# A change to a kernel

A Trainium2 kernel in raw Bass. Each change is traced through the code before it is run; then its result is given, and at the end why.

## The inputs

From the reference program:

~~~python
D_MODEL = 1024
BATCH = 1
SEQ = 1024
DEPTH = 2
DEC_BATCH = 8
DEC_SEQ = 16
PAST_LEN = 128
CHUNK = 64
Q_BLOCK = 128
N_MIXERS = 2
N_MLA = (DEPTH + 1) // 2
N_SB = DEPTH // 2
MLA_HEADS = 8
MLA_NOPE = 128
MLA_ROPE = 64
MLA_V = 128
MLA_Q_LORA = 512
MLA_KV_LORA = 256
MLA_IN = MLA_Q_LORA + MLA_KV_LORA + MLA_ROPE
ROPE_THETA = 10000.0
SB_HEADS = 16
SB_HEAD_DIM = 64
SB_WIDTH = SB_HEADS * SB_HEAD_DIM
D_FF = 4 * D_MODEL
EPS = 1e-6
kernel_name = 'hybrid_mla_stickbreaking_streaming_step'
_drawn_inputs = setup_inputs
def setup_inputs(seed: int = 0) -> dict:
    key = jax.random.key(seed)
    ks = jax.random.split(key, 24)
    f32 = jnp.float32
    def w(k, shape, fan_in):
        return jax.random.normal(k, shape, f32) * (fan_in ** -0.5)
    def gain(k, shape):
        return 1.0 + 0.1 * jax.random.normal(k, shape, f32)
    return {
        'x_prompt': jax.random.normal(ks[0], (BATCH, SEQ, D_MODEL), f32),
        'x_sample': jax.random.normal(ks[1], (DEC_BATCH, DEC_SEQ, D_MODEL), f32),
        'cache_mla_ckv': jax.random.normal(ks[2], (N_MLA, DEC_BATCH, PAST_LEN, MLA_KV_LORA), f32),
        'cache_mla_krope': jax.random.normal(ks[3], (N_MLA, DEC_BATCH, PAST_LEN, MLA_ROPE), f32),
        'cache_sb_k': jax.random.normal(ks[4], (N_SB, DEC_BATCH, PAST_LEN, SB_HEADS, SB_HEAD_DIM), f32),
        'cache_sb_v': jax.random.normal(ks[5], (N_SB, DEC_BATCH, PAST_LEN, SB_HEADS, SB_HEAD_DIM), f32),
        'norm_mix': gain(ks[6], (DEPTH, D_MODEL)),
        'norm_mlp': gain(ks[7], (DEPTH, D_MODEL)),
        'norm_final': gain(ks[8], (D_MODEL,)),
        'mla_w_in': w(ks[9], (N_MLA, D_MODEL, MLA_IN), D_MODEL),
        'mla_g_q': gain(ks[10], (N_MLA, MLA_Q_LORA)),
        'mla_w_qb': w(ks[11], (N_MLA, MLA_Q_LORA, MLA_HEADS * (MLA_NOPE + MLA_ROPE)), MLA_Q_LORA),
        'mla_g_kv': gain(ks[12], (N_MLA, MLA_KV_LORA)),
        'mla_w_kvb': w(ks[13], (N_MLA, MLA_KV_LORA, MLA_HEADS * (MLA_NOPE + MLA_V)), MLA_KV_LORA),
        'mla_w_o': w(ks[14], (N_MLA, MLA_HEADS * MLA_V, D_MODEL), MLA_HEADS * MLA_V),
        'sb_w_in': w(ks[15], (N_SB, D_MODEL, 3 * SB_WIDTH), D_MODEL),
        'sb_w_o': w(ks[16], (N_SB, SB_WIDTH, D_MODEL), SB_WIDTH),
        'mlp_w_up': w(ks[17], (DEPTH, D_MODEL, D_FF), D_MODEL),
        'mlp_w_down': w(ks[18], (DEPTH, D_FF, D_MODEL), D_FF),
    }
def setup_inputs(seed=0):
    import zlib
    import numpy as np
    out = dict(_drawn_inputs(seed))
    spreads = {}
    factors = {'mla_g_q': 3.319}
    for name, (base, spread) in spreads.items():
        noise = np.random.default_rng([zlib.crc32(name.encode()), seed]).standard_normal(out[name].shape)
        drawn = base * np.exp(spread * noise) if base else spread * noise
        out[name] = __import__('jax').numpy.asarray(drawn.astype(out[name].dtype))
    for name, factor in factors.items():
        out[name] = (out[name] * factor).astype(out[name].dtype)
    return out
~~~

## The kernel

This version passes the check below. Parts that the changes do not touch are left out, as marked.

~~~python
from contextlib import ExitStack
import numpy as np
import concourse.bass as bass
from concourse import mybir
F32 = mybir.dt.float32
F32R = mybir.dt.float32r
BF16 = mybir.dt.bfloat16
ACT = mybir.ActivationFunctionType
ALU = mybir.AluOpType
AX = mybir.AxisListType
P = 128
D_MODEL = 1024
KT = D_MODEL // P
SEQ = 1024
DEC_BATCH, DEC_SEQ, PAST = 8, 16, 128
NPT = SEQ // P
NT = NPT + 1
TOK = NT * P
HEADS, NOPE, ROPE, VDIM = 8, 128, 64, 128
Q_LORA, KV_LORA = 512, 256
QT, CT = Q_LORA // P, KV_LORA // P
MLA_IN = Q_LORA + KV_LORA + ROPE
SB_HEADS, SB_DIM = 16, 64
D_FF = 4 * D_MODEL
EPS = 1e-6
# ... lines 26 to 31 left out
GQ = 2 * P
def semaphores(nc, names):
    return {n: nc.alloc_semaphore(n) for n in names.split()}
def f32(ap):
    return ap.bitcast(F32)
def product(pe, out, w, m, start, stop):
    pe.matmul(out, w[0], m[0], start=start, stop=False)
    pe.matmul(out, w[0], m[1], start=False, stop=False)
    return pe.matmul(out, w[1], m[0], start=False, stop=stop)
def swap_halves(ap, heads):
    return ap.rearrange("p (h i c) -> p h i c", h=heads, i=2)[:, :, ::-1, :]
class Signal:
    def __init__(self, nc, name, credit=0):
        self.sem, self.credit = nc.alloc_semaphore(name), credit
    def start(self, engine):
        engine.sem_inc(self.sem, self.credit)
    def wait(self, engine, count):
        engine.wait_ge(self.sem, count + self.credit)
def mla_input_stage(nc, io, scratch):
    with nc.cleanup_on_exit(), ExitStack() as ctx:
        def sb(name, shape, dt=F32):
            return ctx.enter_context(nc.sbuf_tensor(name, shape, dt))
        x_in = [sb(f"a_x{u}", [P, D_MODEL]) for u in range(2)]
        square_junk = sb("a_junk", [P, D_MODEL])
        xn = sb("a_xn", [P, D_MODEL])
# ... lines 57 to 61 left out
        h_t = [[sb(f"a_h{u}{s}", [P, KT, P], F32R) for s in "hl"] for u in range(2)]
        w_in = sb("a_winh", [P, KT, MLA_IN], F32R)
# ... lines 64 to 67 left out
        w_in = [w_in, sb("a_winl", [P, KT, MLA_IN], F32R)]
# ... lines 69 to 80 left out
        rs = sb("a_rs", [P, NT, 3])
        half = sb("a_half", [P, 1])
        bank = ctx.enter_context(nc.psum_tensor("a_ps", [P, 8, 512], F32))
# ... lines 84 to 90 left out
        ident = io["ident"]
# ... lines 92 to 95 left out
        w_lo = [s["a_w_lo_pool"], s["a_w_lo_dve"]]
# ... lines 97 to 99 left out
        block = ctx.enter_context(nc.Block())
# ... lines 101 to 185 left out
            def weights_hi(n):
                act.wait_ge(w_arrived[n], 16)
                raw, hi, _ = pieces[n]
                act.copy(hi, raw).then_inc(s["a_w_hi"], 1)
# ... lines 190 to 230 left out
            def weights_rest(n):
                pool.wait_ge(s["a_w_hi"], n + 1)
                raw, hi, lo = pieces[n]
                pool.tensor_tensor(lo, raw, f32(hi), ALU.subtract).then_inc(w_lo[0], 1)
# ... lines 235 to 288 left out
            def weights_rest(n):
                dve.wait_ge(s["a_w_hi"], n + 1)
                raw, hi, lo = pieces[n]
                dve.tensor_tensor(lo, raw, f32(hi), ALU.subtract).then_inc(w_lo[1], 1)
# ... lines 293 to 406 left out
    first = P if keys == 640 else 0
    chunks, at = [], first
# ... lines 409 to 419 left out
STEPS = 2 * NPT
# ... lines 421 to 428 left out
        def sb(name, shape, dt=F32):
            return ctx.enter_context(nc.sbuf_tensor(name, shape, dt))
        wq_raw = sb("b_wq_raw", [P, QT, 2, NOPE])
        wkv_raw = sb("b_wkv_raw", [P, CT, 2, NOPE + VDIM])
        wq = [sb(f"b_wq{s}", [P, QT, 2, NOPE], F32R) for s in "hl"]
        wkv = [sb(f"b_wkv{s}", [P, CT, 2, NOPE + VDIM], F32R) for s in "hl"]
        qn = [sb(f"b_qn{s}", [P, 2, TOK], F32R) for s in "hl"]
        kn = [sb(f"b_kn{s}", [P, 2, SEQ], F32R) for s in "hl"]
        v = [sb(f"b_v{s}", [P, NPT, 2 * VDIM], F32R) for s in "hl"]
        qr = sb("b_qr", [P, 2, SEQ], F32R)
        prob = [sb(f"b_p{u}", [P, SEQ]) for u in range(3)]
        pt = [[sb(f"b_pt{u}{s}", [P, NPT, GQ], F32R) for s in "hl"] for u in range(2)]
        o_st = [sb(f"b_o{u}", [P, GQ]) for u in range(2)]
        stat = sb("b_stat", [P, STEPS, 4])
        bank = ctx.enter_context(nc.psum_tensor("b_ps", [P, 8, 512], F32))
        score = [bank[:, 2 * u:2 * u + 2, :].rearrange("p b c -> p (b c)") for u in range(2)]
        cqT, ckvT, krT, ident = io["cqT"], io["ckvT"], io["krT"], io["ident"]
        def signal(name, credit=0):
            return Signal(nc, name, credit)
        wq_in, wkv_in, qr_in = signal("b_wq_in"), signal("b_wkv_in"), signal("b_qr_in")
        w_hi, w_lo = signal("b_w_hi"), signal("b_w_lo")
# ... lines 450 to 455 left out
        recip, normed = signal("b_recip"), signal("b_normed")
# ... lines 457 to 466 left out
        block = ctx.enter_context(nc.Block())
# ... lines 468 to 490 left out
            def body(i, more_weights, more_pairs):
                for g in range(GROUPS - 1):
                    store(i, g)
                if more_weights:
                    w_lo.wait(sp, 2 * (i + 2))
                    load_weights(i + 2)
                if more_pairs:
                    s_done.wait(sp, STEPS * (i + 1))
                    load_rotary(i + 1)
                store(i, GROUPS - 1)
# ... lines 501 to 510 left out
            def weights_hi(i):
                wq_in.wait(act, 32 * (i + 1))
                act.copy(wq[0][:], wq_raw[:]).then_inc(w_hi.sem, 1)
                wkv_in.wait(act, 16 * (i + 1))
                act.copy(wkv[0][:], wkv_raw[:]).then_inc(w_hi.sem, 1)
# ... lines 516 to 578 left out
            def weights_lo(i):
                w_hi.wait(dve, 2 * i + 1)
                dve.tensor_tensor(wq[1][:], wq_raw[:], f32(wq[0][:]), ALU.subtract).then_inc(w_lo.sem, 1)
                w_hi.wait(dve, 2 * i + 2)
                dve.tensor_tensor(wkv[1][:], wkv_raw[:], f32(wkv[0][:]), ALU.subtract).then_inc(w_lo.sem, 1)
# ... lines 584 to 726 left out
def mla_sample_stage(nc, io, scratch):
    assert (PAST + DEC_SEQ - 1) // CHUNK <= PAST // CHUNK
    with nc.cleanup_on_exit(), ExitStack() as ctx:
        def sb(name, shape, dt=F32):
            return ctx.enter_context(nc.sbuf_tensor(name, shape, dt))
        def signal(name, credit=0):
            return Signal(nc, name, credit)
# ... lines 734 to 746 left out
        stat = sb("c_stat", [P, DEC_BATCH, 4])
        bank = ctx.enter_context(nc.psum_tensor("c_ps", [P, 8, 512], F32))
        q_smp, ckvT, krT, ident = io["q_smp"], io["ckvT"], io["krT"], io["ident"]
        SMP = slice(SEQ, TOK)
        w_in, cache_in, qr_loaded, qr_ready = (signal(f"c_{n}") for n in ("w", "cache", "qrl", "qrr"))
# ... lines 752 to 754 left out
        recip, normed, t_done, t_out = (signal(f"c_{n}") for n in ("rc", "nd", "t", "to"))
        pv_done, lat_out, o_done, o_out, stored = (signal(f"c_{n}") for n in ("pv", "lo", "o", "oo", "st"))
        block = ctx.enter_context(nc.Block())
        @block.sync
        def _(sp):
            sp.dma_start(w_kvb[:].rearrange("p k h c -> p k (h c)"),
                         io["mla_w_kvb"][0].rearrange("(k p) n -> p k n", p=P)).then_inc(w_in.sem, 16)
            sp.dma_start(qr_in[:], scratch["qr"][:, :, SMP].rearrange("h p c -> p h c")).then_inc(
                qr_loaded.sem, 16)
            for dst, src in ((cache_c[:], io["cache_mla_ckv"][0].rearrange("b s c -> s b c")),
                             (cache_r[:, :, 0, :], io["cache_mla_krope"][0].rearrange("b s c -> s b c")),
                             (cache_r[:, :, 1, :], io["cache_mla_krope"][0].rearrange("b s c -> s b c")),
                             (new_c[:], io["new_s_ckv"][0].rearrange("b s c -> s b c"))):
                sp.dma_start(dst, src).then_inc(cache_in.sem, 16)
            o_out.wait(sp, 2)
            sp.dma_start(scratch["oT"][:, :, SMP].rearrange("h p c -> p h c"), o_all[:]).then_inc(
                stored.sem, 16)
            stored.wait(sp, 16)
# ... lines 773 to 907 left out
class NormToFeatures:
    def __init__(self, nc, ctx, name, x, gain, xn, junk, h_t, bank, ident):
        self.x, self.gain, self.xn, self.junk, self.h_t, self.bank = x, gain, xn, junk, h_t, bank
        self.ident = ident
        self.stat = ctx.enter_context(nc.sbuf_tensor(f"{name}_stat", [P, NT, 3], F32))
        self.half = ctx.enter_context(nc.sbuf_tensor(f"{name}_half", [P, 1], F32))
        self.squared, self.mean, self.rs, self.normed, self.turned, self.hi, self.lo, self.half_set = (
            Signal(nc, f"{name}_{n}") for n in ("sq", "mean", "rs", "xn", "xt", "hi", "lo", "half"))
    def act_squares(self, act, t):
        if t >= 1:
            self.squared.wait(act, t)
        act.activation(self.junk[:], self.x[:, t, :], ACT.Square,
                       accum_out=self.stat[:, t, 0:1]).then_inc(self.squared.sem, 1)
    def pool_start(self, pool):
        pool.memset(self.half[:], -0.5).then_inc(self.half_set.sem, 1)
        self.half_set.wait(pool, 1)
    def pool_inverse_rms(self, pool, t):
        self.squared.wait(pool, t + 1)
        pool.tensor_scalar(self.stat[:, t, 1:2], self.stat[:, t, 0:1], 1.0 / D_MODEL, EPS,
                           ALU.mult, ALU.add).then_inc(self.mean.sem, 1)
# ... lines 928 to 936 stand in the diff
    def pe_transposes(self, pe, t):
        self.normed.wait(pe, t + 1)
        for b in range(2):
            if t >= 2:
                self.lo.wait(pe, 2 * (t - 2) + b + 1)
            for c in range(4):
                k = 4 * b + c
                last = pe.transpose(self.bank[:, 2 * (t % 2) + b, c * P:(c + 1) * P],
                                    self.xn[t % 2][:, k * P:(k + 1) * P], self.ident[:])
            last.then_inc(self.turned.sem, 1)
    def _bank(self, t, b):
        return self.bank[:, 2 * (t % 2) + b, :].rearrange("p (k c) -> p k c", k=4)
    def act_hi(self, act, t):
        for b in range(2):
            self.turned.wait(act, 2 * t + b + 1)
            act.copy(self.h_t[0][:, 4 * b:4 * b + 4, t * P:(t + 1) * P], self._bank(t, b)).then_inc(
                self.hi.sem, 1)
    def dve_lo(self, dve, t):
        for b in range(2):
# ... lines 956 to 962 stand in the diff
    HALVES = 2
    DOWN = NT * HALVES
    O_PIECES = ((0, 1), (1, 3), (3, 6), (6, 9))
    x = io["x"]
    with nc.cleanup_on_exit(), ExitStack() as ctx:
        name = f"m{layer}"
        def sb(n, shape, dt=F32, stack=ctx):
            return stack.enter_context(nc.sbuf_tensor(f"{name}_{n}", shape, dt))
        def signal(n, credit=0):
            return Signal(nc, f"{name}_{n}", credit)
        def split(n, shape, stack=ctx):
            hi = sb(f"{n}h", shape, F32R, stack)
# ... lines 975 to 987 stand in the diff
        w_up.append([sb(f"up1{s}", [P, KT, P], F32R) for s in "hl"])
        up_raw = sb("up_raw", [P, KT, P])
        dn_raw = sb("dn_raw", [P, D_MODEL])
        with ExitStack() as early:
            junk = sb("junk", [P, D_MODEL], BF16, early)
        relu = [sb(f"relu{u}", [P, GROUP]) for u in range(2)]
# ... lines 994 to 999 stand in the diff
        o_hi, o_lo = signal("ohi"), signal("olo")
        up_in, up_hi, up_lo = signal("upin"), signal("uphi"), signal("uplo", 1)
        dn_in, dn_hi, dn_lo = signal("dnin"), signal("dnhi"), signal("dnlo", 1)
# ... lines 1003 to 1008 stand in the diff
            def load_w_o(k):
                sp.dma_start(w_o_t[k][0][:], w_o[k * P:(k + 1) * P, :]).then_inc(w_in[k].sem, 16)
            def load_outputs(g):
                a, b = (t * P for t in O_PIECES[g])
                sp.dma_start(o_raw[:, :, a:b], scratch["oT"][:, :, a:b].rearrange(
# ... lines 1014 to 1016 left out
            for k in range(1, KT):
                load_w_o(k)
            load_outputs(1)
            if load_x:
                sp.dma_start(x[:, 0:NPT, :], io["x_prompt"][0].rearrange("(t p) d -> p t d", p=P)).then_inc(
                    x_in.sem, 16)
                sp.dma_start(x[:, NPT, :], io["x_sample"].rearrange("b s d -> (b s) d")).then_inc(x_in.sem, 16)
            sp.dma_start(gain[:], io["norm_mlp"][layer:layer + 1, :].broadcast_to([P, D_MODEL])).then_inc(
                gain_in.sem, 16)
            for g in range(2, len(O_PIECES)):
# ... lines 1027 to 1038 stand in the diff
            def output_hi(t):
                g = [a <= t < b for a, b in O_PIECES].index(True)
                cols = slice(t * P, (t + 1) * P)
                o_in[g].wait(act, 16)
                act.copy(h_t[0][:, :, cols], o_raw[:, :, cols]).then_inc(o_hi.sem, 1)
            for k in range(KT):
                w_in[k].wait(act, 16)
                act.copy(w_o_t[k][1][0][:], w_o_t[k][0][:]).then_inc(w_hi.sem, 1)
# ... lines 1047 to 1050 left out
            for t in range(NT + 1):
                if t < NT:
                    added.wait(act, HALVES * (t + 1))
                    norm.act_squares(act, t)
# ... lines 1055 to 1061 stand in the diff
                    act.copy(w_up[j % 2][0][:], up_raw[:]).then_inc(up_hi.sem, 1)
                up_split(0)
                up_split(1)
                for j in range(CH):
                    dn_in.wait(act, 16 * (CH * c + j + 1))
                    dn_done.wait(act, DOWN + DOWN * c)
                    act.copy(w_dn[j][0][:], dn_raw[:]).then_inc(dn_hi.sem, 1)
                    for g in range(3):
                        n = 3 * j + g
                        up_done.wait(act, 12 * c + n + 1)
                        sq_done.wait(act, 12 * c + n - 1)
                        act.activation(relu[n % 2][:], bank[:, (n + 2) % 4, 0:GROUP], ACT.Relu).then_inc(
                            relu_done.sem, 1)
                        relu_done.wait(act, 12 * c + n + 1)
                        act.activation(u_t[0][:, j, g * GROUP:(g + 1) * GROUP], relu[n % 2][:],
# ... lines 1077 to 1094 stand in the diff
                                       ALU.subtract).then_inc(up_lo.sem, 1)
                up_rest(0)
                up_rest(1)
                for j in range(CH):
                    dn_hi.wait(pool, CH * c + j + 1)
                    pool.tensor_tensor(w_dn[j][1][:], dn_raw[:], f32(w_dn[j][0][:]), ALU.subtract).then_inc(
# ... lines 1101 to 1106 stand in the diff
            u_lo.start(dve)
            sq_done.start(dve)
            def add(t, half, count):
                n = HALVES * t + half
                dn_done.wait(dve, count + n + 1)
                cols = slice(half * 512, (half + 1) * 512)
                dve.tensor_tensor(x[:, t, cols], bank[:, 4 + n % 3, :], x[:, t, cols], ALU.add).then_inc(
                    added.sem, 1)
            def output_lo(t):
                o_hi.wait(dve, t + 1)
                hi, lo = (h[:, :, t * P:(t + 1) * P] for h in h_t)
                dve.tensor_tensor(lo, o_raw[:, :, t * P:(t + 1) * P], f32(hi), ALU.subtract).then_inc(o_lo.sem, 1)
            output_lo(0)
            for k in range(1, KT, 2):
                w_hi.wait(dve, k + 1)
                raw, (hi, lo) = w_o_t[k]
                dve.tensor_tensor(lo[:], raw[:], f32(hi[:]), ALU.subtract).then_inc(w_lo[1].sem, 1)
            output_lo(1)
            output_lo(2)
            if load_x:
                x_in.wait(dve, 32)
            gain_in.wait(dve, 16)
            for t in range(NT + 2):
                if t < NT:
                    for half in range(HALVES):
                        add(t, half, 0)
                if t + 3 < NT:
                    output_lo(t + 3)
                if 1 <= t <= NT:
# ... lines 1136 to 1142 stand in the diff
                    relu_done.wait(dve, 12 * c + n + 1)
                    u_lo.wait(dve, 12 * c + n - 1)
                    dve.tensor_tensor(sq[n % 2][:], relu[n % 2][:], relu[n % 2][:], ALU.mult).then_inc(
                        sq_done.sem, 1)
                    u_hi.wait(dve, 12 * c + n + 1)
# ... lines 1148 to 1156 stand in the diff
            dn_done.start(pe)
            def down(t, half, w, weights, count, ready=None):
                n = HALVES * t + half
                added.wait(pe, count + n - 2)
                for j, d in enumerate(weights):
                    if ready:
                        ready(j)
                    last = product(pe, bank[:, 4 + n % 3, :], [u[:, j, t * P:(t + 1) * P] for u in w],
                                   [m[:, half * 512:(half + 1) * 512] for m in d], j == 0,
                                   j == len(weights) - 1)
                last.then_inc(dn_done.sem, 1)
            for t in range(NT):
                o_lo.wait(pe, t + 1)
                for half in range(HALVES):
                    down(t, half, h_t, [w for _, w in w_o_t], 0,
                         (lambda k: w_lo[k % 2].wait(pe, k // 2 + 1)) if t == half == 0 else None)
                if t >= 2:
# ... lines 1174 to 1180 stand in the diff
                    up_lo.wait(pe, CH * c + j + 1)
# ... lines 1182 to 1228 stand in the diff
                    rows = scratch["q"]
                else:
                    rows = io[f"new_{'s' if t == NPT else 'p'}_sb_{'k' if kind == 1 else 'v'}"][0].rearrange(
# ... lines 1232 to 1319 stand in the diff
    STEPS = 2 * PAIR_STEPS
    PREPARE_TASKS = [(kind, a, 4 * half, 4) for kind in range(2) for a in range(2) for half in range(2)]
    PREPARE_TASKS[-1:] = [(1, 1, 4, 2), (1, 1, 6, 2)]
    PREPARE = len(PREPARE_TASKS)
# ... lines 1324 to 1336 left out
        pair, _, q = cls.where(n)
# ... lines 1338 to 1343 left out
    def before(cls, n, last=False):
        return sum(len(cls.tasks(m, last)) for m in range(n))
def sb_attention_stage(nc, io, scratch):
# ... lines 1347 to 1349 left out
    with nc.cleanup_on_exit(), ExitStack() as ctx:
        def sb(name, shape, dt=F32):
            return ctx.enter_context(nc.sbuf_tensor(name, shape, dt))
        def signal(name, credit=0):
            return Signal(nc, name, credit)
        raw = [sb(f"e_raw_{x}", [P, NPT, 2, 2, SB_DIM]) for x in "qk"]
        v_raw = sb("e_raw_v", [P, NPT, 2, SB_DIM])
        q_st = [sb(f"e_q{u}", [P, 2, SEQ], F32R) for u in range(2)]
        k_tt = [[sb(f"e_k{u}{s}", [P, 2, SEQ], F32R) for s in "hl"] for u in range(2)]
        v = [[sb(f"e_v{u}{s}", [P, NPT, 3 * SB_DIM], F32R) for s in "hl"] for u in range(2)]
# ... lines 1360 to 1362 left out
        pt = [[sb(f"e_pt{u}{s}", [P, NPT, GQ], F32R) for s in "hl"] for u in range(2)]
        o_st = [sb(f"e_o{u}", [P, GQ]) for u in range(2)]
        zero = sb("e_zero", [P, 1])
        bank = ctx.enter_context(nc.psum_tensor("e_ps", [P, 8, 512], F32))
# ... lines 1367 to 1378 left out
        def operand(pair, index):
# ... lines 1380 to 1384 left out
            hi, lo = (k[:, a, cols] for k in k_tt[pair])
# ... lines 1386 to 1390 left out
        block = ctx.enter_context(nc.Block())
        @block.sync
        def _(sp):
# ... lines 1394 to 1410 left out
            def body(i, last):
                for pair in range(2):
                    for g in range(4):
                        store(i, 4 * pair + g)
                        if g == 1 and not (last and pair == 0) and not (last and pair == 1):
                            v_lo.wait(sp, 2 * i + pair + 2)
                            load_values(2 * i + pair + 2)
                        if g == 2 and not last:
                            t_done.wait(sp, S.PREPARE + TASKS * i + S.before(
                                pair * S.PAIR_STEPS + S.PREPARE_AT[-1] + 1))
                            load_queries_keys(2 * i + pair + 2)
# ... lines 1422 to 1433 left out
        def _(act):
# ... lines 1435 to 1437 left out
            def weights(i, n, last=False):
                first, _, used = score_columns(S.where(n)[2])
# ... lines 1440 to 1446 left out
            def prepare_hi(pair, index, m):
                hi = operand(pair, index)[0]
# ... lines 1449 to 1477 left out
            def body(i, last):
                for n in range(S.STEPS):
                    m = n + S.OUTPUT_LAG
                    if not (last and m >= S.STEPS):
                        step(i, m, last)
                    if n % 4 == 3:
                        output(i, n // 4)
                    if not (last and m >= S.STEPS):
                        transposed_hi(i, m, last)
# ... lines 1487 to 1509 left out
            def body(i, last):
                for n in range(S.STEPS):
                    if not (last and n + S.AHEAD >= S.STEPS):
                        weigh(i, n + S.AHEAD)
# ... lines 1514 to 1555 left out
            def body(i, last):
                for n in range(S.STEPS):
                    if not (last and n + S.AHEAD >= S.STEPS):
                        scan(i, n + S.AHEAD)
                    pair, m = S.where(n)[0], n % S.PAIR_STEPS
                    if m == S.VALUES_AT and not (last and pair == 1):
                        values_lo(2 * i + pair + 1, 1 - pair)
                    transposed_lo(i, n, last)
# ... lines 1564 to 1629 left out
            def body(i, last):
                for n in range(S.STEPS):
                    step(i, n + S.VALUES_LAG, last)
                    if n % 2 == 1:
                        values(i, n // 2, last)
# ... lines 1635 to 1644 left out
def sb_sample_stage(nc, io, scratch):
    PAIRS = SB_HEADS // 2
    HALF = PAIRS // 2
    STEPS = 2 * DEC_BATCH
    ROWS = 2 * DEC_SEQ
    with nc.cleanup_on_exit(), ExitStack() as ctx:
        def sb(name, shape, dt=F32):
            return ctx.enter_context(nc.sbuf_tensor(name, shape, dt))
        def signal(name, credit=0):
            return Signal(nc, name, credit)
# ... lines 1655 to 1668 left out
        bank = ctx.enter_context(nc.psum_tensor("f_ps", [P, 8, 512], F32))
# ... lines 1670 to 1677 left out
        t_done, t_out, pv_done, o_out, stored = (signal(f"f_{n}") for n in ("t", "to", "pv", "oo", "st"))
        block = ctx.enter_context(nc.Block())
# ... lines 1680 to 1697 left out
        def _(pool):
            pool.memset(q_z[:, 0:DEC_BATCH // 2], 0.0).then_inc(zeroed.sem, 1)
        @block.scalar
        def _(act):
            zeroed.wait(act, 2)
            for j in range(2):
                qt_done.wait(act, j + 1)
                for c in range(HALF):
                    for a in range(2):
                        rows, at = slice(a * SB_DIM, (a + 1) * SB_DIM), (2 * c + a) * DEC_SEQ
# ... lines 1708 to 1739 left out
        def _(dve):
# ... lines 1741 to 1755 left out
            def output(n):
                b, half = n // 2, n % 2
                pv_done.wait(dve, n + 1)
                for a in range(2):
                    rows = slice(a * SB_DIM, (a + 1) * SB_DIM)
# ... lines 1761 to 1783 left out
        def _(pe):
            ident = io["ident"]
# ... lines 1786 to 1803 left out
            def scores(n):
                b, half = n // 2, n % 2
# ... lines 1806 to 1815 left out
            def transposes(n):
# ... lines 1817 to 1820 left out
                pe.transpose(bank[0:DEC_SEQ, 4 + n % 2, P:2 * P], take[n % 2][:, PAST:KEYS],
                             ident[:]).then_inc(t_done.sem, 1)
            def values(n):
                b, half = n // 2, n % 2
# ... lines 1825 to 1837 left out
            for n in range(STEPS):
# ... lines 1839 to 1842 left out
                transposes(n)
                if n == 0:
                    new_v_in.wait(pe, 16)
# ... lines 1846 to 1898 stand in the diff
            return ctx.enter_context(nc.sbuf_tensor(name, shape, dt))
        io["ident"] = sb("ident", [P, P])
        io["ident16"] = sb("ident16", [P, P], BF16)
        io["chunk_mask"] = sb("chunk_mask", [P, P], BF16)
        io["causal_mask"] = sb("causal_mask", [P, P + DEC_SEQ], BF16)
        scratch = {
            "qr": nc.dram_tensor("scratch_qr", (HEADS, P, TOK), F32, kind="Internal").ap(),
            "oT": nc.dram_tensor("scratch_oT", (KT, P, TOK), F32, kind="Internal").ap(),
        }
        scratch["q"] = nc.dram_tensor("scratch_q", (TOK, D_MODEL), F32, kind="Internal").ap()
        with ExitStack() as mla:
            io["cqT"] = [mla.enter_context(nc.sbuf_tensor(f"cqT{s}", [P, QT, TOK], F32R)) for s in "hl"]
            io["ckvT"] = [mla.enter_context(nc.sbuf_tensor(f"ckvT{s}", [P, CT, TOK], F32R)) for s in "hl"]
            io["krT"] = [mla.enter_context(nc.sbuf_tensor(f"krT{s}", [P, TOK], F32R)) for s in "hl"]
            mla_input_stage(nc, io, scratch)
            io["q_smp"] = mla.enter_context(nc.sbuf_tensor("q_smp", [P, HEADS, P], F32))
# ... lines 1915 to 1926 stand in the diff
_OUTS = [("y_prompt", (1, SEQ, D_MODEL)), ("y_sample", (DEC_BATCH, DEC_SEQ, D_MODEL)),
         ("new_p_ckv", (1, 1, SEQ, KV_LORA)), ("new_p_krope", (1, 1, SEQ, ROPE)),
         ("new_p_sb_k", (1, 1, SEQ, SB_HEADS, SB_DIM)), ("new_p_sb_v", (1, 1, SEQ, SB_HEADS, SB_DIM)),
# ... lines 1930 to 1932 left out
def shape_constants():
    half = ROPE // 2
    inv = (THETA ** (-np.arange(0, ROPE, 2) / ROPE)).astype(np.float32)
    pos = np.arange(TOK, dtype=np.float32)
# ... lines 1937 to 1939 left out
    def by_tile(a, b):
        both = np.concatenate([a, b], axis=1).reshape(NT, P, 2 * half)
# ... lines 1942 to 1955 left out
    arrays, io = {}, {}
# ... lines 1957 to 1961 left out
    for name, shape in _OUTS:
        io[name] = nc.dram_tensor(name, shape, F32, kind="ExternalOutput").ap()
# ... lines 1964 to 1966 left out
~~~

## The check

Each version is built for the chip and then run in the instruction-level simulator with its race detector on. The run must end, and the outputs must be finite and agree with the reference within bounds. A version can fail by a data race, a semaphore race, a deadlock, NaN or inf, wrong values, a read of memory that it has not written, or a refusal by the build. The simulator fills memory that was never written with NaN and refuses most reads of bytes that still belong to an earlier tile.

## Change 1, to the kernel above

~~~diff
--- before.py
+++ after.py
@@ -928,9 +928,11 @@
         self.mean.wait(pool, t + 1)
         pool.tensor_tensor(self.stat[:, t, 2:3], self.stat[:, t, 1:2], self.half[:],
                            ALU.pow).then_inc(self.rs.sem, 1)
-    def dve_scale(self, dve, t):
+    def dve_scale(self, dve, t, stored=None):
         self.rs.wait(dve, t + 1)
-        if t >= 2:
+        if t >= 2 and stored:
+            stored[t % 2].wait(dve, 16 * (t // 2))
+        elif t >= 2:
             self.turned.wait(dve, 2 * (t - 1))
         dve.scalar_tensor_tensor(out=self.xn[t % 2][:], in0=self.x[:, t, :], scalar=self.stat[:, t, 2:3],
                                  in1=self.gain[:], op0=ALU.mult, op1=ALU.mult).then_inc(self.normed.sem, 1)
@@ -956,7 +958,13 @@
             self.hi.wait(dve, 2 * t + b + 1)
             hi, lo = (h[:, 4 * b:4 * b + 4, t * P:(t + 1) * P] for h in self.h_t)
             dve.tensor_tensor(lo, self._bank(t, b), f32(hi), ALU.subtract).then_inc(self.lo.sem, 1)
-def output_and_mlp_stage(nc, io, scratch, layer, w_o, load_x):
+def tokens_split(nc, ctx, name):
+    hi = ctx.enter_context(nc.sbuf_tensor(f"{name}_h", [P, KT, TOK], F32R))
+    with nc.sbuf_tensor(f"{name}_raw", [P, KT, TOK], F32) as raw:
+        pass
+    return raw, (hi, ctx.enter_context(nc.sbuf_tensor(f"{name}_l", [P, KT, TOK], F32R)))
+def output_and_mlp_stage(nc, io, scratch, layer, w_o, load_x, tokens, next_gain):
+    final = layer == 1
     CH = 4
     CHUNKS = D_FF // (CH * P)
     GROUP = TOK // 3
@@ -975,13 +983,15 @@
             with ExitStack() as before:
                 raw = sb(f"{n}r", shape, F32, before)
             return raw, (hi, sb(f"{n}l", shape, F32R, stack))
-        o_raw, h_t = split("h", [P, KT, TOK])
+        o_raw, h_t = tokens
         w_o_t = [split(f"dn{u}", [P, D_MODEL]) for u in range(CH)]
         w_dn = [w for _, w in w_o_t]
         with ExitStack() as early:
             w_o_t += [split(f"wo{u}", [P, D_MODEL], early) for u in range(CH, KT)]
             gain = sb("gain", [P, D_MODEL], stack=early)
         u_t = [sb(f"u{s}", [P, CH, TOK], F32R) for s in "hl"]
+        with ExitStack() as late:
+            gain_2 = sb("gain2", [P, D_MODEL], stack=late)
         w_up = [[sb(f"up0{s}", [P, KT, P], F32R) for s in "hl"]]
         with ExitStack() as early:
             xn = [sb(f"xn{u}", [P, D_MODEL], stack=early) for u in range(2)]
@@ -994,6 +1004,8 @@
         sq = [sb(f"sq{u}", [P, GROUP]) for u in range(2)]
         bank = ctx.enter_context(nc.psum_tensor(f"{name}_ps", [P, 8, 512], F32))
         norm = NormToFeatures(nc, ctx, f"{name}n", x, gain, xn, junk, h_t, bank, io["ident"])
+        norm_2 = NormToFeatures(nc, ctx, f"{name}f", x, gain_2, xn, junk, h_t, bank, io["ident"])
+        y_out = [signal(f"yout{u}") for u in range(2)]
         x_in, gain_in = signal("x"), signal("gain")
         w_in, o_in = [signal(f"w{k}") for k in range(KT)], [signal(f"o{g}") for g in range(len(O_PIECES))]
         w_hi, w_lo = signal("whi"), [signal("wlo_pool"), signal("wlo_dve")]
@@ -1003,6 +1015,10 @@
         up_done, dn_done = signal("up", 4), signal("dn", 1)
         relu_done, sq_done, u_hi, u_lo = signal("relu", 4), signal("sq", 2), signal("uhi"), signal("ulo", 2)
         added = signal("add", 3)
+        def chunks(engine, body):
+            with engine.Fori(0, CHUNKS - 1) as c:
+                body(c, False)
+            body(CHUNKS - 1, True)
         block = ctx.enter_context(nc.Block())
         @block.sync
         def _(sp):
@@ -1027,12 +1043,25 @@
                 load_outputs(g)
             up_rows = io["mlp_w_up"][layer].rearrange("(k p) f -> p k f", p=P)
             down_rows = io["mlp_w_down"][layer].rearrange("(f p) d -> f p d", p=P)
-            with sp.Fori(0, CHUNKS) as c:
+            def body(c, last):
                 for j in range(CH):
                     up_lo.wait(sp, CH * c + j)
                     sp.dma_start(up_raw[:], up_rows[:, :, bass.ds((CH * c + j) * P, P)]).then_inc(up_in.sem, 16)
                     dn_lo.wait(sp, CH * c + j)
                     sp.dma_start(dn_raw[:], down_rows[CH * c + j]).then_inc(dn_in.sem, 16)
+                if not last:
+                    return
+                up_done.wait(sp, 12 * c + 9)
+                sp.dma_start(gain_2[:], next_gain.broadcast_to([P, D_MODEL])).then_inc(gain_in.sem, 16)
+                if final:
+                    for t in range(NT):
+                        norm_2.normed.wait(sp, t + 1)
+                        rows = io["y_prompt"][0, t * P:(t + 1) * P, :] if t < NPT else \
+                            io["y_sample"].rearrange("b s d -> (b s) d")
+                        sp.dma_start(rows, xn[t % 2][:]).then_inc(y_out[t % 2].sem, 16)
+                    for u in range(2):
+                        y_out[u].wait(sp, 16 * ((NT + 1 - u) // 2))
+            chunks(sp, body)
         @block.scalar
         def _(act):
             relu_done.start(act)
@@ -1055,7 +1084,7 @@
                 if t >= 1:
                     norm.act_hi(act, t - 1)
             norm.turned.wait(act, 2 * NT)
-            with act.Fori(0, CHUNKS) as c:
+            def body(c, last):
                 def up_split(j):
                     up_in.wait(act, 16 * (CH * c + j + 1))
                     up_done.wait(act, 3 * (CH * c + j) - 3)
@@ -1077,18 +1106,28 @@
                                        ACT.Square).then_inc(u_hi.sem, 1)
                     if j + 2 < CH:
                         up_split(j + 2)
+                if not last:
+                    return
+                for t in range(NT + 1):
+                    if t < NT:
+                        added.wait(act, DOWN + DOWN * c + HALVES * (t + 1))
+                        norm_2.act_squares(act, t)
+                    if t >= 1 and not final:
+                        norm_2.act_hi(act, t - 1)
+            chunks(act, body)
         @block.gpsimd
         def _(pool):
             up_lo.start(pool)
             dn_lo.start(pool)
             norm.pool_start(pool)
+            norm_2.pool_start(pool)
             for k in range(0, KT, 2):
                 w_hi.wait(pool, k + 1)
                 raw, (hi, lo) = w_o_t[k]
                 pool.tensor_tensor(lo[:], raw[:], f32(hi[:]), ALU.subtract).then_inc(w_lo[0].sem, 1)
             for t in range(NT):
                 norm.pool_inverse_rms(pool, t)
-            with pool.Fori(0, CHUNKS) as c:
+            def body(c, last):
                 def up_rest(j):
                     up_hi.wait(pool, CH * c + j + 1)
                     pool.tensor_tensor(w_up[j % 2][1][:], up_raw[:], f32(w_up[j % 2][0][:]),
@@ -1101,6 +1140,10 @@
                         dn_lo.sem, 1)
                     if j + 2 < CH:
                         up_rest(j + 2)
+                if last:
+                    for t in range(NT):
+                        norm_2.pool_inverse_rms(pool, t)
+            chunks(pool, body)
         @block.vector
         def _(dve):
             added.start(dve)
@@ -1136,7 +1179,7 @@
                     norm.dve_scale(dve, t - 1)
                 if t >= 2:
                     norm.dve_lo(dve, t - 2)
-            with dve.Fori(0, CHUNKS) as c:
+            def body(c, last):
                 for n in range(12):
                     j, g = n // 3, n % 3
                     cols = slice(g * GROUP, (g + 1) * GROUP)
@@ -1148,9 +1191,17 @@
                     sq_done.wait(dve, 12 * c + n + 1)
                     dve.tensor_tensor(u_t[1][:, j, cols], sq[n % 2][:], f32(u_t[0][:, j, cols]),
                                       ALU.subtract).then_inc(u_lo.sem, 1)
-                for t in range(NT):
-                    for half in range(HALVES):
-                        add(t, half, DOWN + DOWN * c)
+                if last:
+                    gain_in.wait(dve, 32)
+                for t in range(NT + 2 if last else NT):
+                    if t < NT:
+                        for half in range(HALVES):
+                            add(t, half, DOWN + DOWN * c)
+                    if last and 1 <= t <= NT:
+                        norm_2.dve_scale(dve, t - 1, y_out if final else None)
+                    if last and t >= 2 and not final:
+                        norm_2.dve_lo(dve, t - 2)
+            chunks(dve, body)
         @block.tensor
         def _(pe):
             up_done.start(pe)
@@ -1174,7 +1225,7 @@
                     norm.pe_transposes(pe, t - 2)
             norm.pe_transposes(pe, NT - 2)
             norm.pe_transposes(pe, NT - 1)
-            with pe.Fori(0, CHUNKS) as c:
+            def body(c, last):
                 for n in range(12):
                     j, g = n // 3, n % 3
                     relu_done.wait(pe, 12 * c + n - 3)
@@ -1182,47 +1233,53 @@
                     if j == 0:
                         norm.lo.wait(pe, 2 * (NT if g == 2 else NT - 1))
                     for k in range(KT):
-                        last = product(pe, bank[:, (n + 2) % 4, 0:GROUP], [w[:, k, :] for w in w_up[j % 2]],
+                        done = product(pe, bank[:, (n + 2) % 4, 0:GROUP], [w[:, k, :] for w in w_up[j % 2]],
                                        [h[:, k, g * GROUP:(g + 1) * GROUP] for h in h_t], k == 0, k == KT - 1)
-                    last.then_inc(up_done.sem, 1)
+                    done.then_inc(up_done.sem, 1)
                 dn_lo.wait(pe, CH * (c + 1))
                 for t in range(NT):
                     u_lo.wait(pe, 12 * c + 9 + t // 3 + 1)
                     for half in range(HALVES):
                         down(t, half, u_t, w_dn, DOWN + DOWN * c)
-def sb_input_stage(nc, io, scratch):
+                    if last and not final and t >= 2:
+                        if t == 2:
+                            relu_done.wait(pe, 12 * (c + 1))
+                        norm_2.pe_transposes(pe, t - 2)
+                if last and not final:
+                    norm_2.pe_transposes(pe, NT - 2)
+                    norm_2.pe_transposes(pe, NT - 1)
+            chunks(pe, body)
+def sb_input_stage(nc, io, scratch, h_t):
     WIDTH = 512
     GROUPS_W = 3 * D_MODEL // WIDTH
     PIECES = 4
-    x = io["x"]
     with nc.cleanup_on_exit(), ExitStack() as ctx:
         def sb(name, shape, dt=F32):
             return ctx.enter_context(nc.sbuf_tensor(name, shape, dt))
         def signal(name, credit=0):
             return Signal(nc, name, credit)
-        h_t = [sb(f"d_h{s}", [P, KT, TOK], F32R) for s in "hl"]
-        gain = sb("d_gain", [P, D_MODEL])
-        xn = [sb(f"d_xn{u}", [P, D_MODEL]) for u in range(2)]
-        junk = sb("d_junk", [P, D_MODEL], BF16)
-        w_raw = [sb(f"d_wraw{u}", [P, 2, WIDTH]) for u in range(2)]
-        w = [[sb(f"d_w{u}{s}", [P, 2, WIDTH], F32R) for s in "hl"] for u in range(2 * PIECES)]
+        w = []
+        for u in range(2 * PIECES):
+            hi = sb(f"d_w{u}h", [P, 2, WIDTH], F32R)
+            with nc.sbuf_tensor(f"d_w{u}raw", [P, 2, WIDTH], F32) as raw:
+                pass
+            w.append((raw, hi, sb(f"d_w{u}l", [P, 2, WIDTH], F32R)))
         stage = [sb(f"d_out{u}", [P, WIDTH]) for u in range(3)]
         bank = ctx.enter_context(nc.psum_tensor("d_ps", [P, 8, 512], F32))
-        norm = NormToFeatures(nc, ctx, "dn", x, gain, xn, junk, h_t, bank, io["ident"])
-        gain_in, w_in = signal("d_gain_in"), [signal(f"d_w_in{u}") for u in range(2)]
-        w_hi, w_lo = signal("d_w_hi"), signal("d_w_lo")
+        w_in = [signal(f"d_w_in{u}") for u in range(2 * PIECES)]
+        w_hi, w_lo = signal("d_w_hi"), [signal("d_wlo_dve"), signal("d_wlo_pool")]
         done, copied, stored = signal("d_done"), signal("d_copied"), [signal(f"d_st{u}") for u in range(3)]
         TASKS = GROUPS_W * NT
+        N = GROUPS_W * PIECES
         block = ctx.enter_context(nc.Block())
         @block.sync
         def _(sp):
-            sp.dma_start(gain[:], io["norm_mix"][1:2, :].broadcast_to([P, D_MODEL])).then_inc(gain_in.sem, 16)
             def load(n):
                 g, j = n // PIECES, n % PIECES
-                if n >= 2:
-                    w_lo.wait(sp, n - 1)
-                sp.dma_start(w_raw[n % 2][:], io["sb_w_in"][0].rearrange("(k p) n -> p k n", p=P)[
-                    :, 2 * j:2 * j + 2, g * WIDTH:(g + 1) * WIDTH]).then_inc(w_in[n % 2].sem, 16)
+                if g >= 2:
+                    done.wait(sp, NT * (g - 1))
+                sp.dma_start(w[n % (2 * PIECES)][0][:], io["sb_w_in"][0].rearrange("(k p) n -> p k n", p=P)[
+                    :, 2 * j:2 * j + 2, g * WIDTH:(g + 1) * WIDTH]).then_inc(w_in[n % (2 * PIECES)].sem, 16)
             def destination(g, t):
                 kind, cols = g // 2, slice((g % 2) * WIDTH, (g % 2 + 1) * WIDTH)
                 if kind == 0:
@@ -1232,88 +1289,58 @@
                         "b s h c -> (b s) (h c)")
                     t = 0 if t == NPT else t
                 return rows[t * P:(t + 1) * P, cols]
-            for n in range(PIECES + 2):
+            for n in range(2 * PIECES):
                 load(n)
             for n in range(TASKS):
                 copied.wait(sp, n + 1)
                 sp.dma_start(destination(n // NT, n % NT), stage[n % 3][:]).then_inc(stored[n % 3].sem, 16)
-                piece = (n // NT + 1) * PIECES + n % NT + 2
-                if n % NT < PIECES and piece < GROUPS_W * PIECES:
+                piece = (n // NT + 1) * PIECES + n % NT
+                if n % NT < PIECES and 2 * PIECES <= piece < N:
                     load(piece)
             for u in range(3):
                 stored[u].wait(sp, 16 * TASKS // 3)
         @block.scalar
         def _(act):
             def weights_hi(n):
-                w_in[n % 2].wait(act, 16 * (n // 2 + 1))
-                g = n // PIECES
-                if g >= 2:
-                    done.wait(act, NT * (g - 1))
-                act.copy(w[n % (2 * PIECES)][0][:], w_raw[n % 2][:]).then_inc(w_hi.sem, 1)
-            for t in range(2):
-                norm.act_squares(act, t)
-                weights_hi(2 * t)
-                weights_hi(2 * t + 1)
-            for t in range(2):
-                norm.act_squares(act, t + 2)
-                norm.act_hi(act, t)
+                w_in[n % (2 * PIECES)].wait(act, 16 * (n // (2 * PIECES) + 1))
+                raw, hi, _ = w[n % (2 * PIECES)]
+                act.copy(hi[:], raw[:]).then_inc(w_hi.sem, 1)
+            for n in range(PIECES):
+                weights_hi(n)
             for n in range(TASKS):
                 g, t = n // NT, n % NT
-                if t < PIECES and g + 1 < GROUPS_W:
-                    weights_hi((g + 1) * PIECES + t)
-                if n + 4 < NT:
-                    norm.act_squares(act, n + 4)
-                if n + 2 < NT:
-                    norm.act_hi(act, n + 2)
+                if t >= NT - PIECES and g + 1 < GROUPS_W:
+                    weights_hi((g + 1) * PIECES + t - (NT - PIECES))
                 done.wait(act, n + 1)
                 if n >= 3:
                     stored[n % 3].wait(act, 16 * (n // 3))
                 act.copy(stage[n % 3][:], bank[:, 4 + n % 4, :]).then_inc(copied.sem, 1)
+        def weights_rest(engine, n):
+            w_hi.wait(engine, n + 1)
+            raw, hi, lo = w[n % (2 * PIECES)]
+            engine.tensor_tensor(lo[:], raw[:], f32(hi[:]), ALU.subtract).then_inc(w_lo[n % 2].sem, 1)
         @block.gpsimd
         def _(pool):
-            norm.pool_start(pool)
-            def weights_lo(n):
-                w_hi.wait(pool, n + 1)
-                hi, lo = w[n % (2 * PIECES)]
-                pool.tensor_tensor(lo[:], w_raw[n % 2][:], f32(hi[:]), ALU.subtract).then_inc(w_lo.sem, 1)
-            for t in range(2):
-                norm.pool_inverse_rms(pool, t)
-                weights_lo(2 * t)
-                weights_lo(2 * t + 1)
-            for t in range(2, 4):
-                norm.pool_inverse_rms(pool, t)
-            for n in range(PIECES, GROUPS_W * PIECES):
-                if n == NT - 1:
-                    norm.pool_inverse_rms(pool, n)
-                weights_lo(n)
-                if n < NT - 1:
-                    norm.pool_inverse_rms(pool, n)
+            for n in range(1, N, 2):
+                weights_rest(pool, n)
         @block.vector
         def _(dve):
-            gain_in.wait(dve, 16)
-            for t in range(NT + 1):
-                if t < NT:
-                    norm.dve_scale(dve, t)
-                if t >= 1:
-                    norm.dve_lo(dve, t - 1)
+            for n in range(0, N, 2):
+                weights_rest(dve, n)
         @block.tensor
         def _(pe):
-            norm.pe_transposes(pe, 0)
-            norm.pe_transposes(pe, 1)
             for n in range(TASKS):
                 g, t = n // NT, n % NT
                 if n >= 4:
                     copied.wait(pe, n - 3)
-                if g == 0:
-                    norm.lo.wait(pe, 2 * (t + 1))
-                w_lo.wait(pe, PIECES * (g + 1))
                 for k in range(KT):
-                    piece = w[(g % 2) * PIECES + k // 2]
+                    if t == 0 and k % 2 == 0:
+                        piece = g * PIECES + k // 2
+                        w_lo[piece % 2].wait(pe, piece // 2 + 1)
+                    _, *piece = w[(g % 2) * PIECES + k // 2]
                     last = product(pe, bank[:, 4 + n % 4, :], [h[:, k, t * P:(t + 1) * P] for h in h_t],
                                    [m[:, k % 2, :] for m in piece], k == 0, k == KT - 1)
                 last.then_inc(done.sem, 1)
-                if g == 0 and t + 2 < NT:
-                    norm.pe_transposes(pe, t + 2)
 class SbSchedule:
     PAIRS = SB_HEADS // 2
     PAIR_STEPS = 2 * NPT
@@ -1846,53 +1873,6 @@
                 if n >= 1:
                     values(n - 1)
             values(STEPS - 1)
-def final_norm_stage(nc, io):
-    x = io["x"]
-    with nc.cleanup_on_exit(), ExitStack() as ctx:
-        def sb(name, shape, dt=F32):
-            return ctx.enter_context(nc.sbuf_tensor(name, shape, dt))
-        gain = sb("g_gain", [P, D_MODEL])
-        junk = sb("g_junk", [P, D_MODEL], BF16)
-        y = sb("g_y", [P, NT, D_MODEL])
-        stat = sb("g_stat", [P, NT, 3])
-        half = sb("g_half", [P, 1])
-        gain_in, squared, mean, rs, half_set, y_done, stored = (
-            Signal(nc, f"g_{n}") for n in ("gain_in", "sq", "mean", "rs", "half_set", "yd", "st"))
-        block = ctx.enter_context(nc.Block())
-        @block.sync
-        def _(sp):
-            sp.dma_start(gain[:], io["norm_final"].rearrange("(o d) -> o d", o=1).broadcast_to(
-                [P, D_MODEL])).then_inc(gain_in.sem, 16)
-            for t in range(NT):
-                y_done.wait(sp, t + 1)
-                rows = io["y_prompt"][0, t * P:(t + 1) * P, :] if t < NPT else \
-                    io["y_sample"].rearrange("b s d -> (b s) d")
-                sp.dma_start(rows, y[:, t, :]).then_inc(stored.sem, 16)
-            stored.wait(sp, 16 * NT)
-        @block.scalar
-        def _(act):
-            for t in range(NT):
-                if t >= 1:
-                    squared.wait(act, t)
-                act.activation(junk[:], x[:, t, :], ACT.Square, accum_out=stat[:, t, 0:1]).then_inc(
-                    squared.sem, 1)
-        @block.gpsimd
-        def _(pool):
-            pool.memset(half[:], -0.5).then_inc(half_set.sem, 1)
-            half_set.wait(pool, 1)
-            for t in range(NT):
-                squared.wait(pool, t + 1)
-                pool.tensor_scalar(stat[:, t, 1:2], stat[:, t, 0:1], 1.0 / D_MODEL, EPS,
-                                   ALU.mult, ALU.add).then_inc(mean.sem, 1)
-                mean.wait(pool, t + 1)
-                pool.tensor_tensor(stat[:, t, 2:3], stat[:, t, 1:2], half[:], ALU.pow).then_inc(rs.sem, 1)
-        @block.vector
-        def _(dve):
-            gain_in.wait(dve, 16)
-            for t in range(NT):
-                rs.wait(dve, t + 1)
-                dve.scalar_tensor_tensor(out=y[:, t, :], in0=x[:, t, :], scalar=stat[:, t, 2:3],
-                                         in1=gain[:], op0=ALU.mult, op1=ALU.mult).then_inc(y_done.sem, 1)
 def build(nc, io):
     with ExitStack() as ctx:
         def sb(name, shape, dt=F32):
@@ -1915,12 +1895,15 @@
             mla_attention_stage(nc, io, scratch)
             mla_sample_stage(nc, io, scratch)
         io["x"] = sb("x", [P, NT, D_MODEL])
-        output_and_mlp_stage(nc, io, scratch, 0, io["mla_w_o"][0], True)
-        sb_input_stage(nc, io, scratch)
+        with ExitStack() as first:
+            tokens = tokens_split(nc, first, "h0")
+            output_and_mlp_stage(nc, io, scratch, 0, io["mla_w_o"][0], True, tokens, io["norm_mix"][1:2, :])
+            sb_input_stage(nc, io, scratch, tokens[1])
         sb_attention_stage(nc, io, scratch)
         sb_sample_stage(nc, io, scratch)
-        output_and_mlp_stage(nc, io, scratch, 1, io["sb_w_o"][0], False)
-        final_norm_stage(nc, io)
+        tokens = tokens_split(nc, ctx, "h1")
+        output_and_mlp_stage(nc, io, scratch, 1, io["sb_w_o"][0], False, tokens,
+                             io["norm_final"].rearrange("(o d) -> o d", o=1))
 _INS = ["x_prompt", "x_sample", "cache_mla_ckv", "cache_mla_krope", "cache_sb_k", "cache_sb_v",
         "norm_mix", "norm_mlp", "norm_final", "mla_w_in", "mla_g_q", "mla_w_qb", "mla_g_kv",
         "mla_w_kvb", "mla_w_o", "sb_w_in", "sb_w_o", "mlp_w_up", "mlp_w_down"]
~~~

### Trace

1. Hunks in order.
- `dve_scale` gains `stored`, a pair of signals that replaces the `turned` wait.
- `tokens_split` moves the hi/lo/raw token buffers out of the stage (36864 B each, raw under lo).
- The output stage takes `tokens` and `next_gain`, and allocates and frees `gain_2` (4096 B) before `w_up`.
- `norm_2` is added with its own stat, half and eight semaphores, and `y_out` is added.
- `chunks` peels the last of 8 chunks, and each engine's `Fori` becomes `body(c, last)` with a tail.
- `sb_input_stage` loses its norm, and raw weights now lie under the lo halves in 8 slots. Semaphores are `w_in[8]` and `w_lo[2]`.
- `final_norm_stage` goes, and `build` rewires the calls.

2. Peeling. `Fori(0, CHUNKS - 1)` runs c=0..6, then `body(7, True)` uses plain integers. Counts such as `12 * c + n + 1` continue: at c=7 `up_done` goes from 84 to 96 plus credit. In the PE body the parameter `last` could be clobbered by the matmul result, but that was renamed `done`, and `down` has its own local `last`. The peeling holds.

3. Which bytes does `gain_2` share? After `late` closes, the next allocation is `up0h`, [P,8,128] F32R, also 4096 B. If freed bytes are reused as in the printed `split`, `gain_2` is `w_up[0][0]`. SP issues its DMA after `up_done.wait(sp, 12 * c + 9)`, so n=0..8 are complete. `w_up[0]` serves j=0 and j=2, whose last product is n=8. Pool's read of that hi half precedes `up_lo`, on which PE waited. No later chunk refills it. The overwrite is ordered.

4. `gain_in` carries two DMAs. DVE waits 16 early. The second is issued only after last-chunk products, which need `norm.lo`, which DVE produced after that wait. So the 16 cannot be met by the second DMA. DVE then waits 32 before `dve_scale` of `norm_2`. Sound.

5. `xn` lies under `up1h` and `up1l`, allocated right after it (two times 4096 B). `norm_2.dve_scale(0)` writes `xn[0]`. It waits `rs`, fed by Pool's `squared` wait, fed by ACT's `added.wait(act, DOWN + DOWN * c + 2)`, fed by `dn_done` of a later matmul. The Trainium skill's TensorE page says MATMULs start and complete in program order, so n=9..11, which read `w_up[1]`, are finished. ACT also waited `up_done` 96 for its last Relu. No live weight is overwritten.

6. `junk` (2048 B) covers relu0 and 512 B of relu1 (1536 B each). The tail's first Square waits for an add that DVE issues after its twelve `u_hi` and `sq_done` waits. Those cover DVE's multiply and ACT's Square reading relu. Closed.

7. Are PSUM banks 0..3 free for the transposes? Up products use `(n + 2) % 4`, drained by Relu. At t=2 PE takes `relu_done.wait(pe, 12 * (c + 1))`, i.e. all 96 drained, before transposing tile 0 into banks 0,1. Tile 1 goes to 2,3; tile 2 waits `norm_2.lo` 1 and then 2. Down products use 4..6. No shared bank.

8. Could the tail deadlock? PE does down(0), down(1), down(2), then transposes(0), needing `normed` 1. DVE does add(0), add(1), scale(0); scale(0) needs squares(0), needing only add(0). down(2,1) has n=5 and needs three adds, which are there. ACT runs squares(1) before act_hi(0), so scale(1) in DVE's t=2 trip is not held by the transpose. DVE's lo(0) waits for transposes(0); PE reaches them without it. Middle trip t=4: down(4,1), n=9, needs 7 adds: add(3,0) follows lo(0), already possible. scale(2) waits `turned` 2, i.e. transposes(0). At the end, transposes(7) and (8) need scale(7), scale(8) at DVE trips 8 and 9; lo(7) is at trip 9, after scale(8). transposes(8) needs lo(6), at trip 8. It drains.

9. `h_t` rewriting: act_hi writes hi after `turned`, so after all last-chunk up products on PE. dve_lo follows `hi`. `o_raw` is long dead. Closed.

10. Final layer. SP waits `normed` t+1 and stores `xn[t % 2]`. scale(2) waits `y_out[0]` 16, scale(3) `y_out[1]` 16, scale(8) `y_out[0]` 64, which is tiles 0,2,4,6. Each semaphore has one DMA in flight, as the DMA page advises. SP ends on 80 (five tiles) and 64 (four). t=0,1 fall through both branches. act_hi, dve_lo and transposes are all skipped under `final`. Consistent.

11. Space in the output stage, in bytes: constants 512+256+256+288=1312; x 36864; tokens 73728; w_dn 32768; u_t 36864 (early `wo4..7` plus gain is exactly 36864); w_up 16384; up_raw and dn_raw 8192; relu and sq 6144. Sum 212256. Each norm's stat and half take 108+4=112, so 212480, or 212576 if rounded up to 32 B units. Usable is about 212,800 (about 208 KiB by the SBUF page). It fits with some 250 B to spare, and allocator rounding is not shown. The input stage shrinks.

12. Input-stage loading. Pieces 0..7 load first. At task 9, piece 8 loads slot 0 with `done.wait(sp, 9)`, so group 0 is finished with it. Last: piece 23 at task 39 needs `done` 36. Pieces 4..7 are excluded from reloading by `2 * PIECES <= piece`. Each of 24 pieces is loaded once.

13. The old `done` wait in `weights_hi` vanished. Could ACT overwrite a hi half PE still reads? For piece 8 ACT is at task 14 and has waited `done` 14 for earlier evacuations, above the 9 needed; generally 9g+5 against 9g. `w_in[slot]` waits 16*(n//8+1): piece 8 needs 32. SP's loads at tasks 9..12 need `copied` up to 13, given by then. No cycle, no race.

14. Lo halves. `lo` and `raw` start together, so subtract is exactly in place; ACT's read of raw is closed by `w_hi`. Even pieces go to DVE and `w_lo[0]`, odd to Pool and `w_lo[1]`; each semaphore has a single incrementer. PE at t=0 waits piece//2+1: piece 3 needs `w_lo[1]` 2. `_, *piece` gives [hi, lo]. Operands are SBUF, legal for Pool. Later t use the same pieces.

15. `h_t` crosses stages without a wait in `sb_input_stage`; its last writers are the previous block's act_hi and dve_lo. `x` crosses this boundary in the printed code likewise, and the block's end code is not printed. Gains are right: `norm_mix[1]` after layer 0, `norm_final` after layer 1.

16. Weighing. No fault was found. The riskiest new access is the `gain_2` DMA over `up0h`, closed by `up_done.wait(sp, 12 * c + 9)`. The remaining risks are the narrow space margin and unseen allocator rounding. The forecast is a pass.

Verdict before the run: it passes the check (chance of passing: 87 in 100).

### Result

The version passed the check.

## Why change 1 passed

A near version deadlocked:

~~~text
DeadlockException: Deadlock detected!
simulate(): machine quiescent with 24 timeline(s) still parked — deadlock:
  core 0 I-17590: parked on SemWait { wait: SyncWait { sync_type: semaphore, id: 142, ant_name: Some("m0_dnlo"), wait_mode: sem_ge_reg, wait_value: None, wait_reg: Some("SP_tmp_4904") }, receive_overhead_ns: 0 }
  core 0 I-5101: parked on SemWait { wait: SyncWait { sync_type: semaphore, id: 144, ant_name: Some("m0_dn"), wait_mode: sem_ge_reg, wait_value: None, wait_reg: Some("Activation_tmp_5098") }, receive_overhead_ns: 8 }
[cut]
~~~

From that version to this one:

~~~diff
--- before.py
+++ after.py
@@ -1234,7 +1234,7 @@
                         norm.lo.wait(pe, 2 * (NT if g == 2 else NT - 1))
                     for k in range(KT):
-                        last = product(pe, bank[:, (n + 2) % 4, 0:GROUP], [w[:, k, :] for w in w_up[j % 2]],
+                        done = product(pe, bank[:, (n + 2) % 4, 0:GROUP], [w[:, k, :] for w in w_up[j % 2]],
                                        [h[:, k, g * GROUP:(g + 1) * GROUP] for h in h_t], k == 0, k == KT - 1)
-                    last.then_inc(up_done.sem, 1)
+                    done.then_inc(up_done.sem, 1)
                 dn_lo.wait(pe, CH * (c + 1))
                 for t in range(NT):
~~~

The place where it could most easily break is the peeled PE body. Its parameter `last` decides whether the tail runs, through `if last and not final and t >= 2:` and `if last and not final:`. The up loop in the same body needs a name for its final matmul; `done = product(...)` with `done.then_inc(up_done.sem, 1)` leaves the parameter alone. `down` also assigns `last`, but inside its own function.

In the near version that line read `last = product(...)`. The name is local to `body`, so after the up loop it held an instruction. If that object is truthy, as the message suggests, the tail was emitted also in the `Fori` body for chunks 0 to 6 of layer 0. There `relu_done.wait(pe, 12 * (c + 1))` is met, and `norm_2.pe_transposes(pe, 0)` waits for `normed`, which needs `dve_scale`, emitted by DVE only after the loop. PE stops, so `dn_done` stalls.

The message fits: ACT is parked on `m0_dn`, its `dn_done.wait(act, DOWN + DOWN * c)`, and SP on `m0_dnlo`, which Pool raises only after ACT's `dn_hi`. PE's own entry is not in the printed part, so its wait is likely, not shown. The rule, Python's local binding, comes from the code.

The trace in hindsight. The forecast was right. Step 2 decided it: it saw that `last` "could be clobbered by the matmul result, but that was renamed `done`", which is the near version's fault. Step 8 traced the tail's waits with that name intact, and its counts recount correctly. Step 11 left allocator rounding open, and step 15 rested on block-end code that is not printed; the pass settles both for the build and the simulator, not for the chip.

To carry over. When a loop body becomes a function with a flag parameter, check that no assignment inside it reuses the flag's name before the flag is tested, since the tail would then be emitted on one engine in every trip.
